# A change to a kernel

A Trainium2 kernel in raw Bass. Each change is traced through the code before it is run; then its result is given, and at the end why.

## The inputs

From the reference program:

~~~python
D_MODEL = 1024
BATCH = 1
SEQ = 512
DEPTH = 2
MIX_WIDTH = D_MODEL
MLA_HEADS = 8
MLA_NOPE_DIM = 64
MLA_ROPE_DIM = 32
MLA_V_DIM = 64
MLA_Q_LORA = 384
MLA_KV_LORA = 256
MLA_WIDTH = MLA_HEADS * MLA_V_DIM
ROPE_THETA = 10000.0
Q_BLOCK = 128
CONV_CH = MIX_WIDTH - MLA_WIDTH
CONV_GROUPS = 8
CONV_K = 31
IN_COLS = MLA_Q_LORA + MLA_KV_LORA + MLA_ROPE_DIM + 2 * CONV_CH
D_FF = 2816
FFN_CONV_K = 3
EPS = 1e-6
DEPTH_2 = 1
HEAD_DIM = 64
N_HEADS = D_MODEL // HEAD_DIM
NSA_HEADS = N_HEADS // 2
SWA_HEADS = N_HEADS - NSA_HEADS
NSA_KV = 2
NSA_GROUP = NSA_HEADS // NSA_KV
SWA_KV = 2
SWA_GROUP = SWA_HEADS // SWA_KV
MIX_WIDTH_2 = (NSA_HEADS + SWA_HEADS) * HEAD_DIM
SWA_WINDOW = 128
NSA_WINDOW = 512
CMP_LEN = 32
CMP_STRIDE = 16
CMP_HIDDEN = 256
SLC_BLOCK = 64
SLC_TOPK = 16
NSA_BRANCHES = 3
BAND_QBLOCK = 128
SLC_QCHUNK = 64
CONV_WIDTH = 3
RMS_EPS = 1e-6
NEG = -1e30
BIG = 1e9
IN_WIDTH = int(sum(IN_SIZES))
IN_SPLITS = [int(v) for v in np.cumsum(IN_SIZES)[:-1]]
def setup_inputs(seed=0):
    out = dict(first_inputs(seed))
    for name, value in second_inputs(seed + 1).items():
        if name != "x":
            out[name + "_2"] = value
    return out
def setup_inputs(seed=0):
    import zlib
    import numpy as np
    out = dict(_drawn_inputs(seed))
    spreads = {}
    factors = {'g_mix': 5.745,
     'g_q': 8.0,
     'g_kv': 8.0,
     'g_conv_ln': 4.236,
     'b_conv_ln': 3.011,
     'g_ffn': 3.615,
     'b_dw_ffn': 2.997,
     'swa_sinks_2': 5.153,
     'conv_b_2': 3.495,
     'b_dw_conv': 3.233}
    for name, (base, spread) in spreads.items():
        noise = np.random.default_rng([zlib.crc32(name.encode()), seed]).standard_normal(out[name].shape)
        drawn = base * np.exp(spread * noise) if base else spread * noise
        out[name] = __import__('jax').numpy.asarray(drawn.astype(out[name].dtype))
    for name, factor in factors.items():
        out[name] = (out[name] * factor).astype(out[name].dtype)
    return out
~~~

## The kernel

This version passes the check below. Parts that the changes do not touch are left out, as marked.

~~~python
import concourse.bass as bass
from concourse import mybir
from contextlib import ExitStack, contextmanager
import numpy as np
P = 128
D, SEQ, DEPTH = 1024, 512, 2
KD = D // P
NT = SEQ // P
EPS = 1e-6
H, NOPE, ROPE, VD = 8, 64, 32, 64
HQ = NOPE + ROPE
QL, KVL = 384, 256
# ... lines 13 to 20 left out
RAW = 4
# ... lines 22 to 30 left out
SLABS = S_DN + 4 * KD
GROUPS = SLABS // RAW
assert SLABS % RAW == 0 and sum(DN_K) == KF
# ... lines 34 to 62 left out
H2, HD2, KV2 = 8, 64, 2
# ... lines 64 to 68 left out
ROPED = [("kc", 0, 512), ("ks", 0, 768), ("kw", 0, 1024), ("kx", 0, 1816)] + \
    [("qn", j, j * HD2) for j in range(4)] + [("qx", j, 1304 + j * HD2) for j in range(4)]
# ... lines 71 to 73 left out
VG, VG_K = 384 + NG, 2
JS = CL // 2
NV, NCMP = KD // VG_K, 2 * JS // 4
# ... lines 77 to 79 left out
AT2 = {slab: n for n, slab in enumerate(SEQ2)}
T_BANK = (0, 1, 0, 1, 0, 1, 2, 3, 0, 1, 0, 2, 7)
S2_O = len(SEQ2)
assert sorted(SEQ2) == sorted([("t", i) for i in range(len(T_ORDER))] + [("v", i) for i in range(NV)] + [("c", i) for i in range(NCMP)])
# ... lines 84 to 93 left out
G2 = DEPTH * GROUPS
SC_CMP, SC_SLC, SC_WIN, SC_SWA = range(4)
PAIRS = H2 // 2
# ... lines 97 to 122 left out
NCP = 32
K_EYE, K_CMP, K_DIAG, K_PREV, K_ROWV, K_INVF, K_TURN, K_SIGN, K_COS, K_SIN = (
    0, 128, 256, 384, 512, 637, 638, 639, 640, 1152)
assert K_DIAG == K_CMP + NT * NCP
# ... lines 127 to 129 left out
        self.sem, self.before, self.per = sem, before, per
# ... lines 131 to 134 left out
        self.eng, self.sem, self.base, self.n, self.total = eng, sem, 0, 0, 0
# ... lines 136 to 142 left out
        outer, before = self.base + self.n, self.total
# ... lines 144 to 148 left out
def build(nc, A, out):
# ... lines 150 to 152 left out
    with ctx:
# ... lines 154 to 161 left out
        raw = sb("raw", [P, RAW, SLAB])
# ... lines 163 to 198 left out
        KB = 1024
# ... lines 200 to 234 left out
        ct_all = at("ct_all", [P, NT, PAIRS, P], 38 * KB)
# ... lines 236 to 243 left out
        cs = at("cs", [P, 2, NT * PAIRS, NCP], 28 * KB)
        mixp = at("mixp", [P, KD, SEQ], 0)
        mix = at("mix", [P, KD, SEQ], 68 * KB)
        hid = at("hid", [P, 4, 2 * NCP], 84 * KB)
        kcT = at("kcT", [P, 2 * NCP], 85 * KB)
        vcn = at("vcn", [P, KV2 * HD2], 85 * KB + 512)
        w2k = at("w2k", [P, 2, 2 * HD2], 86 * KB)
        w2v = at("w2v", [P, 2, HD2], 87 * KB)
# ... lines 252 to 262 left out
        raw_ready = [sem(f"raw_ready{i}") for i in range(RAW)]
        def tally(name, before=0, per=0):
            return Tally(sem(name), before, per)
        hi_ready = tally("hi_ready", 0, SLABS)
        lo_ready = tally("lo_ready", RAW, SLABS)
        slab_used = tally("slab_used", 0, SLABS)
# ... lines 269 to 342 left out
        flat_done = tally("flat_done")
# ... lines 344 to 384 left out
        def slot(n0, k, n):
            return raw[:, n0 % RAW, 0:k * n].rearrange("p (k n) -> p k n", k=k)
# ... lines 387 to 394 left out
        def split_aps(g, n0):
# ... lines 396 to 398 left out
            half = ROPE // 2
            if n0 == S_UQ - 1:
# ... lines 401 to 404 left out
                return [(dst(0, ROPE), src(0, ROPE)), (dst(ROPE, ROPE + half), src(half, ROPE)),
                        (dst(ROPE + half, 2 * ROPE), src(0, half))]
# ... lines 407 to 414 left out
        def _(sp):
            def load(g, n0, dst, src):
                if n0 not in JOINED or isinstance(g, int):
                    sp.wait_ge(lo_ready.sem, g * RAW + (n0 + (n0 + 1 in JOINED and not isinstance(g, int)) - RAW + 1 + lo_ready.before))
                sp.dma_start(dst, src).then_inc(raw_ready[n0 % RAW], 16)
# ... lines 420 to 461 left out
            for p, (kind, i) in enumerate(SEQ2):
                if p == 6:
                    sp.wait_ge(x_done.sem, x_done.at(DEPTH, 0))
                    for dst, t in ((w2k[:, :, 0:HD2], 0), (w2k[:, :, HD2:], 0), (w2v[:, :, :], 1)):
                        sp.dma_start(dst, A["cmp_w2_2"][0, t].rearrange("(m p) n -> p m n", p=P)).then_inc(w2_ready, 16)
                if kind == "t":
# ... lines 468 to 471 left out
                    load(G2, p, slot(p, KD, P)[:, :, 0:HD2], d_in2[:, :, c:c + HD2])
                    sp.dma_start(slot(p, KD, P)[:, :, HD2:P], d_in2[:, :, c + PAIRS * HD2:c + (PAIRS + 1) * HD2])\
# ... lines 474 to 484 left out
            for n, (k0, j) in enumerate([(PAIRS, j) for j in range(4)] + [(0, m // 2) for m in O_ORDER[::2]]):
                to = slot(S2_O + n, PAIRS, 2 * P)
                of = A["w_out_2"][0].rearrange("(z e c p) n -> z e p c n", z=2, e=2, c=PAIRS)[k0 // PAIRS]
                load(G2, S2_O + n, to[0:HD2, :, :], of[0, :, :, j * 2 * P:(j + 1) * 2 * P])
                sp.dma_start(to[HD2:P, :, :], of[1, :, :, j * 2 * P:(j + 1) * 2 * P]).then_inc(o2_ready[n], 16)
# ... lines 490 to 499 left out
        def _(pe):
            mm = nc.tensor.matmul
            def mm3(o, w, m, start, stop):
                (wh, wl), (mh, ml) = w, m
                mm(o, wh, mh, start=start, stop=False)
                mm(o, wh, ml, start=False, stop=False)
                return mm(o, wl, mh, start=False, stop=stop)
            def slab_ready(g, n0):
                pe.wait_ge(lo_ready.sem, g * RAW + (n0 + 1 + lo_ready.before))
            def sum_parts(L, n, of, slot, to=None, start=True, stop=True):
                pe.wait_ge(sum_lo.sem, sum_lo.at(L, n + 1))
                to = STAT if to is None else to
                mm(to[:, :], ones_r[:, :], of[:, slot, 0, :], start=start, stop=False)
                last = mm(to[:, :], ones_r[:, :], of[:, slot, 1, :], start=False, stop=stop)
                if stop:
                    last.then_inc(stat_done.sem, 1)
            def sums(L, n_ready, n_free):
# ... lines 517 to 519 left out
                mm(STAT[:, :], ones[:, :], ssq[:, :], start=True, stop=False)
                pe.wait_ge(ssq_done.sem, ssq_done.at(L, n_ready))
                mm(STAT[:, :], ones[:, :], sq[:, :], start=False, stop=True).then_inc(stat_done.sem, 1)
# ... lines 523 to 540 left out
            def up_slab(g, L, i, s, s0, order, k0, between=None):
# ... lines 542 to 551 left out
                last.then_inc(slab_used.sem, 1)
# ... lines 553 to 555 left out
            def down(g, L, i, s0, xn, behind=None):
                for s in range(8):
# ... lines 558 to 567 left out
                    last.then_inc(slab_used.sem, 1)
                    if behind:
                        behind(s)
            with pe.Fori(0, DEPTH) as L:
                g = L * GROUPS
                for i, (kind, j) in enumerate(IN_ORDER):
# ... lines 574 to 594 left out
                    last.then_inc(slab_used.sem, 1)
                pe.wait_ge(c_copy.sem, c_copy.at(L, KQ + KKV))
                for j in range(H // 2):
# ... lines 598 to 610 left out
                    last.then_inc(slab_used.sem, 1)
# ... lines 612 to 614 left out
                for i in range(H // 2):
# ... lines 616 to 622 left out
                    last.then_inc(kp_done.sem if i < H // 2 - 1 else slab_used.sem, 1)
                def scores(u):
# ... lines 625 to 635 left out
                    for e in range(2):
                        mm(S_B[u % 2][e][:, :], qT[:, 2 * c + e, t * P:(t + 1) * P], kT[:, 2 * c + e, :],
# ... lines 638 to 642 left out
                for t in range(NT):
                    tok = slice(t * P, (t + 1) * P)
# ... lines 645 to 648 left out
                    for k in range(KKV):
                        last = mm3(bank[V_B[t]][:, :], (c_hi[:, KQ + k, tok], c_lo[:, KQ + k, tok]),
                                   [z[:, k, :] for z in w], k == 0, k == KKV - 1)
                    last.then_inc(vp_done.sem if t < NT - 1 else slab_used.sem, 1)
# ... lines 653 to 665 left out
                def values(u):
# ... lines 667 to 670 left out
                    for k in range(NT):
                        for e in range(2):
                            h = 2 * c + e
                            last = mm(O_B[c % 2][e * VD:(e + 1) * VD, t * P:(t + 1) * P], vN[:, k, h * VD:(h + 1) * VD],
# ... lines 675 to 701 left out
                wo(1, 0, KC - 1, KC).then_inc(slab_used.sem, 1)
                for m in range(2, KD - 2):
# ... lines 704 to 706 left out
                    if m % 2 == 1:
                        last.then_inc(slab_used.sem, 1)
# ... lines 709 to 713 left out
                wo(KD - 1, 0, 0, KC).then_inc(slab_used.sem, 1)
                for i, m in enumerate(O_ORDER):
# ... lines 716 to 721 left out
                    last.then_inc(o_even.sem if i % 2 == 0 else slab_used.sem, 1)
# ... lines 723 to 735 left out
            def turned_slab(p, i, between=None):
# ... lines 737 to 755 left out
                last.then_inc(slab_used.sem, 1)
            def value_slab(p, i):
                w = parts2(p, VG_K, VG)
                for t in range(NT):
                    tok = slice(t * P, (t + 1) * P)
                    for kk in range(VG_K):
                        k = i * VG_K + kk
                        last = mm3(VG_B[t][:, 0:VG], (h_hi[:, k, tok], h_lo[:, k, tok]),
                                   (w[0][:, kk, :], w[1][:, kk, :]), k == 0, k == KD - 1)
                last.then_inc(slab_used.sem, 1)
            def hidden_slab(p, i):
# ... lines 767 to 775 left out
                last.then_inc(slab_used.sem, 1)
            def root_columns():
                pe.wait_ge(rr_done.sem, 1)
                for t in range(NT):
                    last = mm(bank[6][:, t:t + 1], zr[0:1, 0, t * P:(t + 1) * P], ones[0:1, 0:1], start=True, stop=True)
                last.then_inc(rcol_mm.sem, 1)
            def cmp_turn(t):
                pe.wait_ge(hidc_done.sem, t + 1)
                for m in range(2):
                    last = nc.tensor.transpose(bank[6 + t][:, m * 2 * NCP:(m + 1) * 2 * NCP], hidc[0:2 * NCP, t, m * P:(m + 1) * P],
                                               const[0:2 * NCP, K_EYE:K_EYE + 2 * NCP])
                last.then_inc(hid_t.sem, 1)
            def cmp_keys():
                pe.wait_ge(w2_ready, 48)
                pe.wait_ge(hid_done.sem, 2)
                for m in range(2):
                    last = mm(bank[4][:, 0:2 * NCP], w2k[:, m, :], hid[:, m, :], start=m == 0, stop=m == 1)
                last.then_inc(kv_mm.sem, 1)
            def cmp_values():
                pe.wait_ge(hid_done.sem, 4)
                pe.wait_ge(sw_done.sem, 9)
                for m in range(2):
                    last = mm(bank[1][0:2 * NCP, 0:HD2], hid[:, 2 + m, :], w2v[:, m, :], start=m == 0, stop=m == 1)
                last.then_inc(kv_mm.sem, 1)
            def half(h):
                return slice(h % 2 * HD2, (h % 2 + 1) * HD2)
            def cmp_scores():
                pe.wait_ge(kv_done.sem, 2)
                pe.wait_ge(rope_done.sem, 8)
                for t in range(NT):
                    for c in range(PAIRS):
                        o = (t % 2 * PAIRS + c) * 2 * NCP
                        last = mm(C_B[t // 2][:, o:o + 2 * NCP], qn[:, c, t * P:(t + 1) * P], kcT[:, :], start=True, stop=True)
                    if t % 2 == 1:
                        last.then_inc(cs_mm.sem, 1)
            def cmp_turned(t):
                pe.wait_ge(coef_done.sem, t // 2 + 1)
                if t >= 2:
                    pe.wait_ge(ct_done.sem, t - 1)
                for c in range(PAIRS):
                    h = (t % 2 * PAIRS + c) * 2
                    last = nc.tensor.transpose(CT_B[t % 2][0:2 * NCP, c * P:(c + 1) * P],
                                               cs[:, t // 2, h:h + 2, :].rearrange("p h n -> p (h n)"), eye)
                last.then_inc(ct_mm.sem, 1)
            def turn_between(k):
                if 3 <= k < 3 + NT:
                    cmp_turned(k - 3)
            for p, (kind, i) in enumerate(SEQ2):
                slab_ready(G2, p)
                if kind == "t":
                    turned_slab(p, i, turn_between if i == len(T_ORDER) - 1 else None)
                elif kind == "v":
                    value_slab(p, i)
                else:
                    hidden_slab(p, i)
                if (kind, i) == ("t", 3):
                    root_columns()
                if (kind, i) == ("t", 6):
                    cmp_turn(0)
                if (kind, i) == ("t", 7):
                    cmp_keys()
                if (kind, i) == ("c", 7):
                    cmp_scores()
                    cmp_turn(1)
                if (kind, i) == ("t", 10):
                    cmp_values()
            pe.wait_ge(sinks_ready, 16)
            def scores2(u):
                b, c, t = UNITS[u]
                q, k = {SC_SLC: (qn, "ks"), SC_WIN: (qn, "kw"), SC_SWA: (qx, "kx")}[b]
                k0, n = keys_of(b, t)
                if u >= 2:
                    pe.wait_ge(e_done.sem, e_done.at(N, 2 * (u - 1)))
                if u == 0:
                    pe.wait_ge(kv_done.sem, 4)
                    pe.wait_ge(sw_done.sem, 10)
                if u == 1:
                    pe.wait_ge(sw_done.sem, 11)
                if b == SC_SWA and t == 0:
                    pe.wait_ge(rope_done.sem, len(ROPED) - PAIRS + 1 + c)
                o = S2_B[u % 2]
                c0 = first_col(b, t)
                for e in range(2):
                    mm(o[e][:, c0:c0 + n * P], q[half(e), c, t * P:(t + 1) * P],
                       k2[k][half(e), k0 * P:(k0 + n) * P], start=True, stop=False)
                for e in range(2):
                    if n == 2 and b == SC_SWA:
                        last = mm(o[e][:, 0:2 * P], eye_b[:, :], band_b[:, :], start=False, stop=True)
                    else:
                        last = mm(o[e][:, c0 + (n - 1) * P:c0 + n * P], eye_b[:, :], band_b[:, P:2 * P], start=False, stop=True)
                    if sink_new(u):
                        last = mm(o[e][:, 2 * P:2 * P + 1], eye, sinks[:, c + PAIRS * e:c + PAIRS * e + 1], start=True, stop=True)
                    last.then_inc(s_done.sem, 1)
            def turn2(u):
                b, c, t = UNITS[u]
                n = keys_of(b, t)[1]
                pe.wait_ge(r_done.sem, r_done.at(N, 2 * (u + 1)))
                for j in range(0, n, 2):
                    hv = HALVES[u] + j // 2
                    if hv >= 2:
                        pe.wait_ge(pt_done.sem, pt_done.at(N, hv - 1))
                    for k in range(j, min(j + 2, n)):
                        for e in range(2):
                            last = nc.tensor.transpose(bank[4 + hv % 2][:, (k % 2 * 2 + e) * P:(k % 2 * 2 + e + 1) * P],
                                                       pr2[:, u % 3, e, k * P:(k + 1) * P], eye)
                    last.then_inc(t_done.sem, 1)
            def values2(u):
                b, c, t = UNITS[u]
                k0, n = keys_of(b, t)
                v0 = {SC_SLC: 0, SC_WIN: 1, SC_SWA: 2}[b] * P
                o = bank[O_BANK[chunk_of(u)]]
                tok = slice(t * P, (t + 1) * P)
                if u == 0:
                    pe.wait_ge(ct_done.sem, NT)
                if t == 0 and b != SC_WIN:
                    if chunk_of(u) == (SC_SWA, 0):
                        pe.wait_ge(sw_done.sem, len(ROPED))
                    for n_ahead in banked_ahead(u):
                        pe.wait_ge(y_done.sem, y_done.at(N, n_ahead))
                    if chunk_of(u) == (SC_WIN, 3):
                        pe.wait_ge(rstd_done.sem, rstd_done.at(N, 3))
                pe.wait_ge(pt_done.sem, pt_done.at(N, HALVES[u + 1]))
                for k in range(n):
                    for e in range(2):
# ... lines 900 to 914 stand in the diff
                w = parts(S2_O + 4 * z + (m // 2 if z == 0 else O_ORDER.index(m) // 2), PAIRS, 2 * P)
                for k in range(k0, k1):
                    kk = k if z else PAIRS + k
                    last = mm3(bank[m][:, :], [p[:, k, m % 2 * P:(m % 2 + 1) * P] for p in w],
                               (h_hi[:, kk, :], h_lo[:, kk, :]), z == 0 and k == 0, z == 1 and k == PAIRS - 1)
                return last
            pe.wait_ge(op_lo.sem, op_lo.at(N, PAIRS))
            for m in range(KD):
                if m % 2 == 0:
                    slab_ready(G2, S2_O + m // 2)
                if m == 6:
                    pe.wait_ge(y_done.sem, y_done.at(N, 7))
                if m == 7:
                    pe.wait_ge(rstd_done.sem, rstd_done.at(N, 4))
                if m == 3:
                    out_part(m, 0, 0, 2)
                    pe.wait_ge(y_done.sem, y_done.at(N, 8))
                    pe.wait_ge(rstd_done.sem, rstd_done.at(N, 3))
                    sum_parts(N, SUM_NSA, s_nsa, 0)
                last = out_part(m, 0, 2 if m == 3 else 0, PAIRS)
                if m % 2 == 1:
                    last.then_inc(slab_used.sem, 1)
            for i, m in enumerate(O_ORDER):
                if i % 2 == 0:
                    slab_ready(G2, S2_O + 4 + i // 2)
                for k in range(PAIRS):
                    if i == 0:
                        pe.wait_ge(op_lo.sem, op_lo.at(N, PAIRS + k + 1))
                    last = out_part(m, 1, k, k + 1)
                last.then_inc(o2_even.sem if i % 2 == 0 else slab_used.sem, 1)
            n_mix = 2 * (PAIRS + 1) + KD - 1
            pe.wait_ge(ssq_done.sem, ssq_done.at(N, n_mix - 1))
            pe.wait_ge(rstd_done.sem, rstd_done.at(N, 4))
            mm(STAT[:, :], ones[:, :], ssq[:, :], start=True, stop=False)
            pe.wait_ge(ssq_done.sem, ssq_done.at(N, n_mix))
            mm(STAT[:, :], ones[:, :], sq[:, :], start=False, stop=False)
            for c in range(2):
                pe.wait_ge(mixsq_done.sem, c + 1)
                last = mm(STAT[:, :], ones[:, :], xsq[:, c, :], start=False, stop=c == 1)
            last.then_inc(stat_done.sem, 1)
            pe.wait_ge(rstd_done.sem, rstd_done.at(N, 5))
            w = [parts(S2_UP + s, KD, P) for s in range(2)]
            for s in range(2):
                slab_ready(G2, S2_UP + s)
                pe.wait_ge(z_done.sem, z_done.at(N, s - 3))
            def up_chunk(s, k):
                last = mm3(bank[s][:, :], (w[s][0][:, k, :], w[s][1][:, k, :]), (h_hi[:, k, :], h_lo[:, k, :]),
                           k == 0, k == KD - 1)
                if k == KD - 1:
                    last.then_inc(slab_used.sem, 1)
            for k in range(KD):
                pe.wait_ge(xsq_done.sem, k + 1)
                last = mm(STAT[:, :], ones[:, :], xsq[:, k % 4, :], start=k == 0, stop=k == KD - 1)
                last.then_inc(xsq_used.sem if k < KD - 1 else stat_done.sem, 1)
                pe.wait_ge(op_lo.sem, op_lo.at(N, KD + k + 1))
                up_chunk(0, k)
                if k >= 4:
                    up_chunk(1, k - 4)
            for k in range(KD - 4, KD):
                up_chunk(1, k)
            for s in range(2, 4):
                up_slab(G2, N, 0, s, S2_UP, range(KD), None)
            with pe.Fori(1, KF // 2) as i:
                up(i + G2, N, i, S2_UP, range(KD))
            with pe.Fori(0, KD // 2 - 1) as i:
                down(i * 2 + G2, N, i, S2_DN, 2 * KD)
            def turn_x(n):
                t, b = divmod(n, 2)
                if n >= 4:
                    pe.wait_ge(xt_done.sem, n - 3)
                for c in range(4):
                    last = nc.tensor.transpose(bank[n % 4][:, c * P:(c + 1) * P], x[:, 4 * b + c, t * P:(t + 1) * P], eye)
                last.then_inc(xt_t.sem, 1)
            pe.wait_ge(x_done.sem, x_done.at(N, 2 * KD))
            pe.wait_ge(zr_done.sem, zr_done.at(N, 2 * KF))
            down(G2 + KD - 2, N, KD // 2 - 1, S2_DN, 2 * KD, lambda s: turn_x(s))
            pe.wait_ge(xt_done.sem, 2 * NT)
            def turn_mix(t, c):
                return nc.tensor.transpose(bank[OUT_B[t][c // 4]][:, c % 4 * P:(c % 4 + 1) * P], mixg[:, c, t * P:(t + 1) * P], eye)
            pe.wait_ge(mixg_done.sem, KD - 1)
# ... lines 995 to 1004 left out
            for t in range(NT):
                tok = slice(t * P, (t + 1) * P)
                mm(STAT[:, t:t + 1], ssq[:, tok], ones[:, 0:1], start=True, stop=False)
                last = mm(STAT[:, t:t + 1], tz[:, 3, tok], ones[:, 0:1], start=False, stop=True)
# ... lines 1009 to 1019 left out
        def _(act):
# ... lines 1021 to 1025 left out
            def split(L, g, n0):
                act.wait_ge(raw_ready[n0 % RAW], (g + (n0 // RAW + 1)) * 16)
                if isinstance(g, int) and g == G2 and SPL <= n0 < S2_O:
# ... lines 1029 to 1033 left out
                    act.wait_ge(slab_used.sem, G2 * RAW + before2(n0) + 1)
                    A_(halves2(n0)[0], raw[:, n0 % RAW, :], ACT.Copy).then_inc(hi_ready.sem, 1)
# ... lines 1036 to 1040 left out
                if n0 >= SPL:
                    act.wait_ge(slab_used.sem, g * RAW + (n0 - SPL + 1))
# ... lines 1043 to 1104 left out
            with link.loop(DEPTH, 5) as L:
                g = L * GROUPS
                for i, (kind, j) in enumerate(IN_ORDER):
# ... lines 1108 to 1117 left out
                    if kind == "c":
                        act.wait_ge(slab_used.sem, g * RAW + (S_IN + i + 1))
# ... lines 1120 to 1153 left out
                for j in range(H // 2):
# ... lines 1155 to 1159 left out
                    act.wait_ge(slab_used.sem, g * RAW + (S_UQ + j + 1))
# ... lines 1161 to 1163 left out
                for i in range(H // 2):
                    if i < H // 2 - 1:
                        act.wait_ge(kp_done.sem, kp_done.at(L, i + 1))
                    else:
                        act.wait_ge(slab_used.sem, g * RAW + (S_UKV + 1))
# ... lines 1169 to 1202 left out
                for t in range(NT):
# ... lines 1204 to 1207 left out
                    else:
                        act.wait_ge(slab_used.sem, g * RAW + (S_UKV + 2))
# ... lines 1210 to 1285 left out
            def step2(n0):
                split(N, G2, n0 + SPL)
                act.wait_ge(slab_used.sem, G2 * RAW + n0 + 1)
            def copied(i):
# ... lines 1290 to 1292 left out
                sc = HD2 ** -0.5 if kind[0] == "q" else 1.0
# ... lines 1294 to 1313 left out
            def hidden_out(t):
                A_(hidc[0:2 * NCP, t, :], bank[6 + t][0:2 * NCP, 0:CHID], ACT.Gelu_apprx_tanh).then_inc(hidc_done.sem, 1)
            def turned_out(t):
                act.wait_ge(hid_t.sem, t + 1)
                for m in range(2):
                    A_(hid[:, 2 * t + m, :], bank[6 + t][:, m * 2 * NCP:(m + 1) * 2 * NCP], ACT.Copy).then_inc(hid_done.sem, 1)
            for p, (kind, i) in enumerate(SEQ2):
# ... lines 1321 to 1333 left out
                if (kind, i) == ("t", 11):
                    act.wait_ge(kv_mm.sem, 2)
                    for e in range(2):
                        A_(vcn[e * NCP:(e + 1) * NCP, e * HD2:(e + 1) * HD2], bank[1][e * NCP:(e + 1) * NCP, 0:HD2],
# ... lines 1338 to 1343 left out
                act.wait_ge(slab_used.sem, G2 * RAW + p + 1)
# ... lines 1345 to 1363 left out
                if (kind, i) == ("t", 7):
                    act.wait_ge(kv_mm.sem, 1)
                    act.wait_ge(flat_done.sem, 2)
                    for e in range(2):
                        A_(kcT[e * HD2:(e + 1) * HD2, e * NCP:(e + 1) * NCP], bank[4][e * HD2:(e + 1) * HD2, e * NCP:(e + 1) * NCP],
# ... lines 1369 to 1371 left out
                if (kind, i) == ("t", 11):
                    for t in range(NT):
                        act.wait_ge(ct_mm.sem, t + 1)
                        A_(ct_all[0:2 * NCP, t, :, :], CT_B[t % 2][0:2 * NCP, :].rearrange("p (c n) -> p c n", c=PAIRS),
                           ACT.Copy).then_inc(ct_done.sem, 1)
            for s in range(len(UNITS) + 2):
# ... lines 1378 to 1404 left out
                if s == U_MID + 6:
                    inv_root(N, 3, 0, H2 * HD2)
# ... lines 1407 to 1412 left out
            inv_root(N, 4, 1, H2 * HD2)
# ... lines 1414 to 1419 left out
            for i, m in enumerate(O_ORDER):
                if i % 2 == 0:
                    act.wait_ge(o2_even.sem, i // 2 + 1)
                else:
                    if i < KD - 1:
                        split(N, G2, S2_O + 4 + i // 2 + SPL)
                    act.wait_ge(slab_used.sem, G2 * RAW + S2_O + 4 + i // 2 + 1)
# ... lines 1427 to 1455 left out
        def _(dve):
# ... lines 1457 to 1460 left out
            def split(g, n0):
                dve.wait_ge(hi_ready.sem, g * RAW + (n0 + 1))
                if isinstance(g, int) and g == G2 and SPL <= n0 < S2_O:
                    hi, lo = halves2(n0)
                    v.tensor_tensor(lo, raw[:, n0 % RAW, :], hi.bitcast(f32), ALU.subtract).then_inc(lo_ready.sem, 1)
# ... lines 1466 to 1485 left out
            for n in range(RAW):
# ... lines 1487 to 1537 left out
            def up(g, L, i, s0, shifts, tap, n_root, ahead=False):
                for j in range(2):
                    for s in (2 * j, 2 * j + 1):
                        if ahead and s == 0:
                            split(g, s0 + s + SPL)
                        dve.wait_ge(slab_used.sem, g * RAW + (s0 + s + 1))
# ... lines 1544 to 1564 left out
            def down2(g, i, splits):
                for s in range(8):
                    if s < splits:
                        split(g, S2_DN + s + SPL)
                    if s % 4 == 3:
                        m = s // 4
                        dve.wait_ge(slab_used.sem, g * RAW + (S2_DN + s + 1))
# ... lines 1572 to 1577 left out
            with link.loop(DEPTH, 2 + KC + 2 * KF) as L:
# ... lines 1579 to 1596 left out
                for i, (kind, j) in enumerate(IN_ORDER):
# ... lines 1598 to 1600 left out
                    if kind == "g":
                        dve.wait_ge(slab_used.sem, g * RAW + (S_IN + i + 1))
# ... lines 1603 to 1609 left out
                    if kind == "r":
                        dve.wait_ge(slab_used.sem, g * RAW + (S_IN + i + 1))
# ... lines 1612 to 1635 left out
                for j in range(H // 2):
                    split(g, S_UQ + j + SPL)
                    dve.wait_ge(slab_used.sem, g * RAW + (S_UQ + j + 1))
# ... lines 1639 to 1708 left out
                for i, m in enumerate(O_ORDER):
                    if i % 2 == 0:
                        dve.wait_ge(o_even.sem, o_even.at(L, i // 2 + 1))
                    else:
                        dve.wait_ge(slab_used.sem, g * RAW + (S_O + 4 + i // 2 + 1))
# ... lines 1714 to 1724 left out
                with dve.Fori(0, KD // 2) as i:
                    for s in range(8):
                        if s % 4 == 3:
                            m = s // 4
                            dve.wait_ge(slab_used.sem, g * RAW + (i * 8 + (S_DN + s + 1)))
# ... lines 1730 to 1740 left out
            def blocks(t):
                src = (kc_rot, vc_raw)[t][:, :].rearrange("p (c j a) -> p a j c", j=CS // 2, a=2)
                for a in range(2):
                    for hd in range(KV2):
                        for e in range(2):
                            v.tensor_copy(xe[a * 64:(a + 1) * 64, t, e * (CS // 2):(e + 1) * (CS // 2), hd * NCP:hd * NCP + NC],
                                          src[hd * 64:(hd + 1) * 64, a, :, e:e + NC])
                for hd in range(KV2):
                    v.memset(xe[:, t, 0:JS, hd * NCP + NC:(hd + 1) * NCP], 0.0)
# ... lines 1750 to 1752 left out
                v.tensor_tensor(xe[:, t, 0:JS, :], xe[:, t, 0:JS, :], pe_cols.to_broadcast([P, JS, 2 * NCP]),
# ... lines 1754 to 1772 left out
            def cmp_front():
                mask = const[:, K_CMP:K_CMP + NT * NCP].rearrange("p (t o c) -> p t o c", t=NT, o=1)
                for z in range(2):
                    dve.wait_ge(cs_mm.sem, z + 1)
                    last = v.tensor_tensor(cs[:, z, :, :].rearrange("p (t h) n -> p t h n", t=2),
                                           C_B[z][:, :].rearrange("p (t h n) -> p t h n", t=2, h=H2),
                                           mask[:, 2 * z:2 * z + 2, :, :].to_broadcast([P, 2, H2, NCP]), ALU.add)
# ... lines 1780 to 1783 left out
                for z in range(2):
                    v.tensor_tensor(cs[:, z, :, :], cs[:, z, :, :],
                                    cm[:, z, :].rearrange("p (h o) -> p h o", o=1).to_broadcast([P, NT * PAIRS, NCP]),
                                    ALU.subtract).then_inc(cs_sub.sem, 1)
            def cmp_back():
# ... lines 1789 to 1801 left out
                for z in range(2):
                    v.tensor_tensor(cs[:, z, :, :], cs[:, z, :, :],
                                    coef[:, z, :].rearrange("p (h o) -> p h o", o=1).to_broadcast([P, NT * PAIRS, NCP]),
                                    ALU.mult).then_inc(coef_done.sem, 1)
            v.memset(kcT[:, :], 0.0).then_inc(flat_done.sem, 1)
            v.memset(vcn[:, :], 0.0).then_inc(flat_done.sem, 1)
# ... lines 1808 to 1937 left out
        def _(pool):
            p = nc.gpsimd
            link = Link(pool, pool_link)
            p.memset(rows[:, :, :], 0.0).then_inc(fixed_p.sem, 1)
            def first(a, b, op):
                p.tensor_tensor(ssq[:, :], a, b, op).then_inc(ssq_done.sem, 1)
            def add(a, n):
                pool.wait_ge(ssq_done.sem, n)
                p.tensor_tensor(ssq[:, :], ssq[:, :], a, ALU.add).then_inc(ssq_done.sem, 1)
            def square(chunk, n):
                pool.wait_ge(ssq_done.sem, n)
                link(p.tensor_tensor(sq[:, :], chunk, chunk, ALU.mult))
                p.tensor_tensor(ssq[:, :], ssq[:, :], sq[:, :], ALU.add).then_inc(ssq_done.sem, 1)
            def square_last(chunk, n):
                pool.wait_ge(ssq_done.sem, n)
                p.tensor_tensor(sq[:, :], chunk, chunk, ALU.mult).then_inc(ssq_done.sem, 1)
            def zero(L, stat):
                pool.wait_ge(stat_done.sem, stat_done.at(L, stat))
                one = ones[:, 0:1].to_broadcast([P, SEQ])
                first(one, one, ALU.subtract)
            def squares(L, n0, count, chunk, ready, stat, whole):
                zero(L, stat)
                for c in range(count):
                    ready(c)
                    (square if whole or c < count - 1 else square_last)(chunk(c), ssq_done.at(L, n0 + c))
            def scaled(L, i, m):
                pool.wait_ge(xf_done.sem, xf_done.at(L, i * 2 + (m + 1)))
                pool.wait_ge(s2_done.sem, s2_done.at(L, i * 2 + m))
                p.tensor_tensor(ssq2[:, :], ssq2[:, :], zr[:, m, :], ALU.add).then_inc(s2_done.sem, 1)
            def squares_down(L, chunk, stat, n0, nx, last):
                if last:
                    one = ones[:, 0:1].to_broadcast([P, SEQ])
                    link(p.tensor_tensor(ssq2[:, :], one, one, ALU.subtract))
                zero(L, stat)
                with link.loop(KD // 2 - 1, 2) as i:
                    for m in range(2):
                        pool.wait_ge(x_done.sem, x_done.at(L, i * 2 + (nx + m + 1)))
                        square(chunk(i, m), ssq_done.at(L, i * 2 + (n0 + m)))
                        if last:
                            scaled(L, i, m)
                for c in range(KD - 2, KD - (not last)):
                    pool.wait_ge(x_done.sem, x_done.at(L, nx + c + 1))
                    square(chunk(KD // 2 - 1, c % 2), ssq_done.at(L, n0 + c))
                    if last:
                        scaled(L, KD // 2 - 1, c % 2)
            pool.wait_ge(fixed.sem, 1)
            with link.loop(DEPTH, KD + 1) as L:
                pool.wait_ge(stat_done.sem, stat_done.at(L, 1))
                pool.wait_ge(ve_done.sem, ve_done.at(L, 1))
                pool.wait_ge(csq_done.sem, csq_done.at(L, 1))
                first(csq[:, 0, :], zr[:, 1, :], ALU.add)
                for c in range(1, KQ):
                    pool.wait_ge(csq_done.sem, csq_done.at(L, c + 1))
                    add(csq[:, c, :], ssq_done.at(L, c))
                pool.wait_ge(stat_done.sem, stat_done.at(L, 2))
                pool.wait_ge(ve_done.sem, ve_done.at(L, 2))
                pool.wait_ge(csq_done.sem, csq_done.at(L, KQ + 1))
                first(csq[:, KQ, :], zr[:, 1, :], ALU.add)
                for c in range(KQ + 1, KQ + KKV):
                    pool.wait_ge(csq_done.sem, csq_done.at(L, c + 1))
                    add(csq[:, c % 4, :], ssq_done.at(L, c))
                def whole(c):
                    pool.wait_ge(tap_done.sem, tap_done.at(L, TAP_ORDER.index((c, TAPS - 1)) + 1))
                pool.wait_ge(stat_done.sem, stat_done.at(L, 3))
                whole(0)
                whole(1)
                first(cacc[:, 0, :], cacc[:, 1, :], ALU.add)
                for c in range(2, KC - 1):
                    whole(c)
                    add(cacc[:, c, :], ssq_done.at(L, Q_CKV + c - 1))
                pool.wait_ge(stat_done.sem, stat_done.at(L, 4))
                pool.wait_ge(cenq_done.sem, cenq_done.at(L, 2))
                first(tz[:, 0, :], tz[:, 1, :], ALU.add)
                for c in range(2, KC):
                    pool.wait_ge(cenq_done.sem, cenq_done.at(L, c + 1))
                    add(tz[:, c, :], ssq_done.at(L, Q_MEAN + c - 1))
                pool.wait_ge(stat_done.sem, stat_done.at(L, 5))
                pool.wait_ge(xs_done.sem, xs_done.at(L, 2))
                first(tz[:, 0, :], tz[:, 1, :], ALU.add)
                for c in range(2, KD):
                    pool.wait_ge(xs_done.sem, xs_done.at(L, c + 1))
                    add(tz[:, c % 4, :], ssq_done.at(L, Q_VAR + c - 1))
                squares_down(L, lambda i, m: x[:, bass.ds(i * 2 + m, 1), :].rearrange("p a n -> p (a n)"), 6, Q_O + 1, KD, True)
            N = DEPTH
            squares(N, 1, PAIRS, lambda c: yw[:, c, :], lambda c: pool.wait_ge(y_done.sem, y_done.at(N, CHUNKS.index((SC_SWA, c)) + 1)), 2, False)
            squares(N, PAIRS + 2, PAIRS, lambda c: yn[:, c, :],
                    lambda c: pool.wait_ge(y_done.sem, y_done.at(N, CHUNKS.index((SC_WIN, c)) + 1)), 3, True)
            n_mix = 2 * (PAIRS + 1)
            squares(N, n_mix + 1, KD - 2, lambda c: mix[:, O_ORDER[c], :], lambda c: pool.wait_ge(mix_done.sem, c + 1), 4, False)
            squares_down(N, lambda i, m: zr[:, m, :], 5, n_mix + KD, 2 * KD, False)
_INS = ["x", "positions", "g_mix", "w_in", "g_q", "w_uq", "g_kv", "w_ukv", "w_dw_conv", "b_dw_conv", "g_conv_ln",
        "b_conv_ln", "w_o", "g_ffn", "w_up", "w_dw_ffn", "b_dw_ffn", "w_down", "g_final", "w_in_2", "w_out_2",
        "attn_pre_norm_2", "attn_post_norm_2", "nsa_out_norm_2", "swa_out_norm_2", "cmp_pos_2", "cmp_w1_2",
        "cmp_w2_2", "swa_sinks_2", "ffn_pre_norm_2", "ffn_post_norm_2", "w_up_2", "conv_w_2", "conv_b_2",
        "w_down_2"]
def constants():
    k = np.zeros((P, KCOLS), np.float32)
    r = np.arange(P)
    k[:, K_EYE:K_EYE + P] = np.eye(P)
    k[:, K_DIAG:K_DIAG + P] = np.where(r[None, :] > r[:, None], -1e30, 0)
    k[:, K_PREV:K_PREV + P] = np.where(r[None, :] <= r[:, None], -1e30, 0)
    ends = np.arange(NC) * CS + CL - 1
    for t in range(NT):
        k[:, K_CMP + t * NCP:K_CMP + t * NCP + NC] = np.where(ends[None, :] <= t * P + r[:, None], 0, -1e30)
        k[:, K_CMP + t * NCP + NC:K_CMP + (t + 1) * NCP] = -1e30
    k[:, K_ROWV] = r >= CL - 1
    i = np.arange(ROPE // 2, dtype=np.float32)
    inv = (1.0 / (np.float32(10000.0) ** (i * 2 / np.float32(ROPE)))).astype(np.float32)
    k[:, K_INVF] = np.tile(inv, 8)
    k[0:32, K_TURN] = 0.25
    k[96:128, K_TURN] = 0.25
    k[:, K_SIGN] = 1
    k[48:64, K_SIGN] = -1
    k[64:80, K_SIGN] = -1
    half = HD2 // 2
    inv = (np.float32(10000.0) ** (-np.arange(half, dtype=np.float32) / np.float32(half))).astype(np.float32)
    a = np.arange(SEQ, dtype=np.float32)[None, :] * np.tile(inv, P // half)[:, None]
    k[:, K_COS:K_COS + SEQ] = np.cos(a)
    k[:, K_SIN:K_SIN + SEQ] = np.sin(a) * np.where(r % HD2 < half, -1, 1)[:, None]
    return k
def kernel(**inputs):
    import concourse.bacc as bacc
    from concourse.bass_utils import run_bass_kernel_spmd
    nc = bacc.Bacc("TRN2", target_bir_lowering=False, num_devices=1)
    arrays = {n: np.ascontiguousarray(inputs[n]) for n in _INS}
    arrays["consts"] = constants()
    aps = {n: nc.dram_tensor(f"in_{n}", a.shape, mybir.dt.from_np(a.dtype), kind="ExternalInput").ap()
           for n, a in arrays.items()}
    out = nc.dram_tensor("out", (1, SEQ, D), mybir.dt.float32, kind="ExternalOutput").ap()
    build(nc, aps, out)
    r = run_bass_kernel_spmd(nc, [{f"in_{n}": a for n, a in arrays.items()}], core_ids=[0])
    return r.results[0]["out"]
~~~

## The check

Each version is built for the chip and then run in the instruction-level simulator with its race detector on. The run must end, and the outputs must be finite and agree with the reference within bounds. A version can fail by a data race, a semaphore race, a deadlock, NaN or inf, wrong values, a read of memory that it has not written, or a refusal by the build. The simulator fills memory that was never written with NaN and refuses most reads of bytes that still belong to an earlier tile.

## Change 1, to the kernel above

~~~diff
--- before.py
+++ after.py
@@ -900,15 +900,16 @@
                         last = mm(o[half(e), tok], v2[:, k0 + k, v0 + e * HD2:v0 + (e + 1) * HD2], pt2[:, u % 2, 2 * k + e, :],
                                   start=b != SC_WIN and k == 0, stop=b == SC_SWA and k == n - 1)
                 if b == SC_WIN:
-                    last = mm(o[:, tok], vcn[0:2 * NCP, :], ct_all[0:2 * NCP, t, c, :], start=False, stop=True)
+                    for e in range(2):
+                        last = mm(o[half(e), tok], vcn[:, e * HD2:(e + 1) * HD2], ct_all[:, t, c, :], start=False, stop=True)
                 last.then_inc(o_done.sem, 1)
             for s in range(len(UNITS) + 3):
                 if s < len(UNITS):
                     scores2(s)
+                if s >= 3:
+                    values2(s - 3)
                 if 2 <= s < len(UNITS) + 2:
                     turn2(s - 2)
-                if s >= 3:
-                    values2(s - 3)
                 if s == U_MID + 5:
                     sums(N, PAIRS + 1, 2)
             def out_part(m, z, k0, k1):
~~~

### Trace

1. The diff, hunk by hunk.
 - First edit, in `values2` for `b == SC_WIN`: one matmul `mm(o[:, tok], vcn[0:2 * NCP, :], ct_all[0:2 * NCP, t, c, :], ...)` becomes two, one per `e`. Each writes `o[half(e), tok]` in `bank[O_BANK[...]]`. Each reads `vcn[:, e * HD2:(e + 1) * HD2]` and `ct_all[:, t, c, :]`. `o_done` now rides on the `e = 1` matmul.
 - Second edit, in the unit loop on TensorE: `values2(s - 3)` moves ahead of `turn2(s - 2)`. It touches `pt_done`, `r_done`, `t_done`, `o_done`, `y_done`, `rstd_done`, banks 4 and 5, and `pt2`.

2. Shapes of the new matmuls. `NCP = 32`, `HD2 = 64`, `KV2 = 2`, so `vcn` is `[128, 128]` and `ct_all` is `[128, 4, 4, 128]`. The old contraction ran over partitions 0 to 63. The new one runs over 0 to 127 on both operands. For `e = 0` the stationary operand is `vcn[:, 0:64]` and the output is partitions 0 to 63; for `e = 1` it is `vcn[:, 64:128]` and partitions 64 to 127. Both inputs start at partition 0, K is 128 on both, M is 64 and N is 128. The outputs start at 0 and 64, which the Trainium skill, "TensorE: Matmul & The Clock Gate", lists as valid tile positions. The operands are legal.

3. Who writes partitions 64 to 127 of `vcn`? `v.memset(vcn[:, :], 0.0).then_inc(flat_done.sem, 1)` covers all 128. ScalarE waits `act.wait_ge(flat_done.sem, 2)` at `("t", 7)`. It then copies into `vcn[e * NCP:(e + 1) * NCP, e * HD2:(e + 1) * HD2]`, partitions 0 to 31 and 32 to 63. TensorE waits `kv_done.sem, 4` in `scores2(0)`. Rows 64 to 127 of `vcn` hold zeros written under that name.

4. Who writes partitions 64 to 127 of `ct_all`? The only printed writer is `A_(ct_all[0:2 * NCP, t, :, :], CT_B[t % 2][0:2 * NCP, :]...)`, for `t` from 0 to 3. It fills partitions 0 to 63, matching `cmp_turned`, whose transposes write `CT_B[t % 2][0:2 * NCP, ...]`. No printed memset names `ct_all`, unlike `kcT` and `vcn`. The first `SC_WIN` unit, at `t = 0`, reads `ct_all[:, 0, c, :]`, 64 partitions past anything written as `ct_all`. The same holds at `t = 1`, 2 and 3 and for every `c`.

5. What do those bytes hold? `ct_all` is placed with `at(..., 38 * KB)` in a shared area where `cs` sits at 28 KB, `mixp` at 0 and `mix` at 68 KB. At fp32 `ct_all` spans 8192 bytes, 38 KB to 46 KB. The other tenants of that range are in lines left out. The upper partitions therefore hold either an earlier tensor's data or bytes never written. For an earlier tensor's data, the product with the zero rows of `vcn` would vanish if finite, but the simulator refuses the read. For unwritten bytes, the read is itself a listed fault. Neither case passes.

6. Accumulation bits. Both new matmuls have `start=False`. For this chunk the partitions `half(e)` and columns `tok` were first written by the `SC_SLC` matmul with `start=b != SC_WIN and k == 0`, and then by the window matmuls. The two new matmuls together cover the same 128 partitions and 128 columns as the old one, so they add where it added. Matmuls finish in program order per the same TensorE page, so `o_done` on the second one covers the first.

7. Can the reorder deadlock? `values2(u)` waits `pt_done` at `HALVES[u + 1]`, which needs the copies of unit `u`'s halves. At `s = 3`, `values2(0)` needs `turn2(0)`, issued at `s = 2`. At `s = 10`, `values2(7)` needs `turn2(7)` from `s = 9`. At the last trip, `s = len(UNITS) + 2`, only `values2` runs, as before. The new dependency is the `y_done` and `rstd_done` waits of `values2(s - 3)` standing before `turn2(s - 2)`. Whether their producers wait on that `t_done` lies in lines left out.

8. Can the reorder race? `turn2` keeps its `r_done` wait and `pt_done.at(N, hv - 1)` before reusing `bank[4 + hv % 2]`. `values2(u)` reads `pt2[:, u % 2]` earlier than before, and the next writer of that slot is unit `u + 2`, whose `t_done` still follows `values2(u)` on TensorE: `values2(0)` at `s = 3`, `turn2(2)` at `s = 4`. That order is no weaker than before.

9. Weighing. The widened read of `ct_all` partitions 64 to 127 occurs on every schedule, at the first `SC_WIN` unit. A hang from step 7 is only possible and no printed line shows one. The expected first failure is the read of bytes not written as `ct_all`.

Verdict before the run: it reads memory that it has not written, or goes out of bounds (chance of passing: 7 in 100).

### Result

The version read memory that it had not written, or went out of bounds.

~~~text
RuntimeError: Attempt to read data for sbuf tensor ct_all_87 (id: 77) accessed memory that's potentially conflicting with
  - xe_hi_91 (line 198, 
~~~

## Trying a fix

Step 4 found this fault: the refused read of `ct_all_87` is the new operand `ct_all[:, t, c, :]`, whose partitions 64 to 127 no printed line writes. The message names `xe_hi_91` as one conflicting tensor and is cut there. For this fix, both operands stop at `2 * NCP`, which is 64.

~~~diff
--- before.py
+++ after.py
@@ -902,5 +902,5 @@
                 if b == SC_WIN:
                     for e in range(2):
-                        last = mm(o[half(e), tok], vcn[:, e * HD2:(e + 1) * HD2], ct_all[:, t, c, :], start=False, stop=True)
+                        last = mm(o[half(e), tok], vcn[0:2 * NCP, e * HD2:(e + 1) * HD2], ct_all[0:2 * NCP, t, c, :], start=False, stop=True)
                 last.then_inc(o_done.sem, 1)
             for s in range(len(UNITS) + 3):
~~~

The two matmuls per unit remain, now over the 64 partitions that the `ct_all` copies fill. Their halves cover the old output, and `o_done` stays on the later one. The reorder also remains. Its hidden risk is that `values2(s - 3)` waits on `y_done` or `rstd_done` whose producer sits, in a left-out line, behind the `t_done` of `turn2(s - 2)`. That would be a deadlock, but nothing printed shows it, so a pass is more likely. Chance of passing: 76 in 100.

The patched version passed the check.

The patched version passed, so 64 partitions on both operands cure the fault; it was not run on a chip. The split into two matmuls and the reorder stay. What is given up is the contraction over 128 partitions, which brought in only rows that `vcn` holds as zeros. The forecast's doubt about a deadlock rested on left-out lines, and the run showed none. The reorder was not run alone.

## Why change 1 failed

The rule comes from the check and the message: the simulator refuses most reads of bytes that still belong to an earlier tile, those of these two matmuls among them. Before the change the slice `0:2 * NCP` on both operands kept the matmul inside the partitions that the copies fill.

Harm on a chip is not settled and not run. The stale rows meet the zeroed rows 64 to 127 of `vcn`, so finite leftovers would add nothing, but the dtype and extent of `xe_hi` are not printed.

The trace in hindsight. The forecast was right, and step 4 decided it.

The message settles the doubt in step 5: the read conflicts with another tensor in those bytes, `xe_hi`.

Step 4's first `SC_WIN` unit at `t = 0` and step 6's shared chunk with `SC_SLC` rested on left-out lines. Step 7 checked the `pt_done` wait, but its "The new dependency" named only `y_done` and `rstd_done`: the `ct_done` and `sw_done` waits of `values2` also moved ahead of `turn2`. The patched version keeps the reorder, so the hang of step 7 and the race of step 8 did not appear in the simulator.

To carry over. When a change widens a matmul operand's partition slice, find a writer for the added partitions under that tensor's name, ordered before the read. Zero rows in the other operand do not stop the simulator from refusing bytes that still belong to an earlier tensor.
